# A change to a kernel

A Trainium2 kernel in raw Bass. Each change is traced through the code before it is run; then its result is given, and at the end why.

## The inputs

From the reference program:

~~~python
D_MODEL = 1024
BATCH = 1
SEQ = 512
DEPTH = 1
N_SUBLAYERS = 3
N_MOD = 3
D_FF = 2816
FFN_RES = 0.5
MLA_HEADS = 8
MLA_Q_LORA = 256
MLA_KV_LORA = 128
MLA_NOPE = 64
MLA_ROPE = 32
MLA_V = 64
MLA_THETA = 10000.0
Q_BLOCK = 128
DIL_PATTERNS = ((128, 1), (512, 4), (2048, 16))
N_DIL_GROUPS = 3
DIL_HEADS_PER_GROUP = 4
DIL_HEAD_DIM = 64
ROPE_THETA = 500000.0
ROPE_PART = DIL_HEAD_DIM // 4
DIL_QKV = 3 * N_DIL_GROUPS * DIL_HEADS_PER_GROUP * DIL_HEAD_DIM
IN_SPLITS = (MLA_Q_LORA, MLA_KV_LORA, MLA_ROPE, DIL_QKV, D_MODEL, D_MODEL)
D_IN = MLA_Q_LORA + MLA_KV_LORA + MLA_ROPE + DIL_QKV + 2 * D_MODEL
NORM_EPS = 1e-6
NEG_INF = -1e30
kernel_name = 'hybrid_mla_dilated_macaron_block'
_drawn_inputs = setup_inputs
def setup_inputs(seed: int = 0) -> dict:
    key = jax.random.key(seed)
    keys = jax.random.split(key, 25)
    f32 = jnp.float32
    def dense(k, shape, gain=1.0):
        return jax.random.normal(k, (DEPTH,) + shape, f32) * (gain * shape[0] ** -0.5)
    def gain_vec(k, dim):
        return 1.0 + 0.1 * jax.random.normal(k, (DEPTH, dim), f32)
    x = jax.random.normal(keys[0], (BATCH, SEQ, D_MODEL), f32)
    c = jax.random.normal(keys[1], (BATCH, D_MODEL), f32)
    positions = (jax.random.randint(keys[2], (BATCH, 1), 0, 2048, dtype=jnp.int32)
                 + jnp.arange(SEQ, dtype=jnp.int32)[None, :]).astype(jnp.int32)
    n_ada = N_SUBLAYERS * N_MOD * D_MODEL
    return {
        'x': x,
        'c': c,
        'positions': positions,
        'w_ada': dense(keys[3], (D_MODEL, n_ada), 0.5),
        'b_ada': 0.02 * jax.random.normal(keys[4], (DEPTH, n_ada), f32),
        'g_pre_ff1': gain_vec(keys[5], D_MODEL),
        'w_gate1': dense(keys[6], (D_MODEL, D_FF)),
        'w_up1': dense(keys[7], (D_MODEL, D_FF)),
        'w_down1': dense(keys[8], (D_FF, D_MODEL)),
        'g_post_ff1': gain_vec(keys[9], D_MODEL),
        'g_pre_mix': gain_vec(keys[10], D_MODEL),
        'w_in': dense(keys[11], (D_MODEL, D_IN)),
        'g_cq': gain_vec(keys[12], MLA_Q_LORA),
        'w_uq': dense(keys[13], (MLA_Q_LORA, MLA_HEADS * (MLA_NOPE + MLA_ROPE))),
        'g_ckv': gain_vec(keys[14], MLA_KV_LORA),
        'w_ukv': dense(keys[15], (MLA_KV_LORA, MLA_HEADS * (MLA_NOPE + MLA_V))),
        'w_o_mla': dense(keys[16], (MLA_HEADS * MLA_V, D_MODEL)),
        'w_o_dil': dense(keys[17], (DIL_HEADS_PER_GROUP * DIL_HEAD_DIM, D_MODEL)),
        'w_out': dense(keys[18], (D_MODEL, D_MODEL)),
        'g_post_mix': gain_vec(keys[19], D_MODEL),
        'g_pre_ff2': gain_vec(keys[20], D_MODEL),
        'w_gate2': dense(keys[21], (D_MODEL, D_FF)),
        'w_up2': dense(keys[22], (D_MODEL, D_FF)),
        'w_down2': dense(keys[23], (D_FF, D_MODEL)),
        'g_post_ff2': gain_vec(keys[24], D_MODEL),
    }
def setup_inputs(seed=0):
    import zlib
    import numpy as np
    out = dict(_drawn_inputs(seed))
    spreads = {}
    factors = {'g_post_ff1': 3.525, 'g_cq': 6.63, 'g_pre_ff2': 2.951, 'g_post_ff2': 3.625}
    for name, (base, spread) in spreads.items():
        noise = np.random.default_rng([zlib.crc32(name.encode()), seed]).standard_normal(out[name].shape)
        drawn = base * np.exp(spread * noise) if base else spread * noise
        out[name] = __import__('jax').numpy.asarray(drawn.astype(out[name].dtype))
    for name, factor in factors.items():
        out[name] = (out[name] * factor).astype(out[name].dtype)
    return out
~~~

## The kernel

This version passes the check below. Parts that the changes do not touch are left out, as marked.

~~~python
import math
from contextlib import ExitStack
import numpy as np
import concourse.bass as bass
from concourse import mybir
F32 = mybir.dt.float32
F32R = mybir.dt.float32r
I32 = mybir.dt.int32
ALU = mybir.AluOpType
ACT = mybir.ActivationFunctionType
AXIS = mybir.AxisListType
P = 128
# ... lines 13 to 16 left out
        self.engine, self.sem, self.n = engine, sem, 0
# ... lines 18 to 22 left out
def encoder_block(nc, ins, out):
    D = ins["x"].shape[2]
    T = ins["x"].shape[1]
    FF = ins["w_gate1"].shape[2]
    KD, KT, KF = D // P, T // P, FF // P
    QL = ins["g_cq"].shape[1]
    KVL = ins["g_ckv"].shape[1]
    NOPE, ROPE, VD = 64, 32, 64
    HM = ins["w_uq"].shape[2] // (NOPE + ROPE)
    HE = NOPE + ROPE
    MLA_SCALE = float(HE) ** -0.5
    G, HG, E = 3, 4, 64
    GW = HG * E
    DIL_SCALE = float(E) ** -0.5
    RP = E // 4
# ... lines 38 to 40 left out
    MM, MP = ROPE // 2, RP // 2
    DIL = 4
# ... lines 43 to 46 left out
    N_KV = N_LAT + KD // 2
# ... lines 48 to 50 left out
    N_V12 = N_D12 + KD
    N_MRG = N_V12 + KD // 2
    MRG = 11
    N_OUT = N_MRG + 2 * MRG
    N_GU2 = N_OUT + 2 * KD
    N_DN2 = N_GU2 + 2 * KF
# ... lines 57 to 63 stand in the diff
    DN_COUNT = (0, 2 * KF, 2 * KF + 2 * KD)
    Y_BANK = ((0, 4), (4, 0), (0, 4))
    def y_bank(d, t):
# ... lines 67 to 73 left out
    with ExitStack() as ctx:
        def sem(name):
            return ctx.enter_context(nc.semaphore(name))
        def sb(scope, name, shape, dt=F32):
            return scope.enter_context(nc.sbuf_tensor(name, shape, dt))
        dil_nm = sb(ctx, "dil_nm", [P, 2, 2, KT, 2])
        dil_z = sb(ctx, "dil_z", [P, 2, 2, KT, 2])
        x = sb(ctx, "x_resid", [P, KT, D])
        w_raw = sb(ctx, "w_raw", [P, RING, 1024])
        w_hi = sb(ctx, "w_hi", [P, RING, 1024], F32R)
        w_lo = sb(ctx, "w_lo", [P, RING, 1024], F32R)
# ... lines 85 to 92 stand in the diff
        RB_N = RB_CKV + 1
        col_a = sb(ctx, "col_a", [P, RA_N])
        col_b = sb(ctx, "col_b", [P, RB_N])
        cond = sb(ctx, "cond", [P, KD])
        ada_col = sb(ctx, "ada_col", [P, 9, KD])
        scale_col = sb(ctx, "scale_col", [P, 3, KD])
        gate_col = sb(ctx, "gate_col", [P, 3, KD])
        stat = sb(ctx, "stat", [P, 160])
        neg_half = sb(ctx, "neg_half", [P, 2])
# ... lines 102 to 113 stand in the diff
            u12 = sb(s, "u12", [P, 2, T])
            u0 = sb(s, "u0", [P, 2, T])
        with ExitStack() as s:
            q_nat = sb(s, "q_nat", [P, KT, HM * HE])
# ... lines 118 to 121 left out
            mq_hi = sb(s, "mq_hi", [P, 2, T], F32R)
            mq_lo = sb(s, "mq_lo", [P, 2, T], F32R)
# ... lines 124 to 136 left out
        with ExitStack() as s:
            qk12 = sb(s, "qk12", [P, KT, 2, 2 * GW])
            dq_hi = sb(s, "dq_hi", [P, 2, T], F32R)
            dq_lo = sb(s, "dq_lo", [P, 2, T], F32R)
            kz_hi = sb(s, "kz_hi", [P, 2, 2, T], F32R)
            kz_lo = sb(s, "kz_lo", [P, 2, 2, T], F32R)
            dpt_hi = sb(s, "dpt_hi", [P, KT, T], F32R)
# ... lines 144 to 156 stand in the diff
            upd = sb(s, "upd", [P, D])
            xn = sb(s, "xn", [P, D])
            h32 = sb(s, "h32", [P, 2, KD, P])
            a_hi = sb(s, "a_hi", [P, RING, 256], F32R)
            a_lo = sb(s, "a_lo", [P, RING, 256], F32R)
            with ExitStack() as s2:
                a_buf = sb(s2, "a_buf", [P, KF * T])
# ... lines 164 to 169 stand in the diff
                sg_b = sb(s2, "sg_b", [P, KT, T])
                mix_max = sb(s2, "mix_max", [P, T])
                mix = sb(s2, "mix", [P, 2, 4, T])
# ... lines 173 to 177 left out
        ps = ctx.enter_context(nc.psum_tensor("ps", [P, 8, 512], F32))
# ... lines 179 to 194 left out
        w_used = sem("w_used")
# ... lines 196 to 222 left out
        v12_half = sem("v12_half")
# ... lines 224 to 247 left out
        pv12_used = sem("pv12_used")
# ... lines 249 to 253 left out
        m_qk_hi = sem("m_qk_hi")
        m_qk_ready = sem("m_qk_ready")
# ... lines 256 to 267 left out
        d12_copied = sem("d12_copied")
        d12_rotated = sem("d12_rotated")
        v12_hi_ready = sem("v12_hi_ready")
        v12_ready = sem("v12_ready")
        kz_clear = sem("kz_clear")
        d_turned = sem("d_turned")
        d_qk_hi = sem("d_qk_hi")
        d_qk_ready = sem("d_qk_ready")
        d_scores = sem("d_scores")
        d_max = sem("d_max")
# ... lines 278 to 280 left out
        d_pt_ready = sem("d_pt_ready")
        pv0_used = sem("pv0_used")
        u_copied = sem("u_copied")
# ... lines 284 to 302 left out
        MU = HM * KT
        D_UNITS = [("local", p, a, t) for p in range(2) for a in range(2) for t in range(KT)] \
            + [("strided", p, 0, r) for p in range(2) for r in range(KT)]
        N_LOCAL = 4 * KT
        def chunks(t):
# ... lines 308 to 315 stand in the diff
        def w_shape(n):
            if N_LAT <= n < N_KV:
# ... lines 318 to 327 left out
        def pt_bank(v):
            kind, _, _, t = D_UNITS[v]
            if kind == "local":
                return ps[:, 5 + v % 2, 0:len(chunks(t)) * P].rearrange("p (c n) -> p c n", n=P)
            return ps[:, 5 + v % 2, :]
        def pt_free(v):
            if v < N_LOCAL:
                h, t = v // KT, v % KT
                return pv0_used, max(0, KT * (h - 1) + min(t + 2, KT)) if h else 0
            return (pv0_used, N_LOCAL) if v < N_LOCAL + KT else (pv12_used, v - N_LOCAL - KT + 1)
        def start_slot(j):
            return a_buf[:, j * D:(j + 1) * D] if j < STAGED else ada_raw[:, j % 4, :]
        block = ctx.enter_context(nc.Block())
        @block.sync
        def _(sp):
# ... lines 343 to 528 left out
        def _(act):
            own = Steps(act, act_own)
            copy, square = ACT.Copy, ACT.Square
# ... lines 532 to 541 left out
            def split_to(n):
                while split[0] <= min(n, N_END - 1):
                    split_block(split[0], split[0])
                    split[0] += 1
# ... lines 546 to 682 left out
            act.activation(col_a[:, :], ps[:, 0, 0:RA_N], copy).then_inc(cols_ready, 1)
# ... lines 684 to 688 left out
            act.activation(col_b[:, :], ps[:, 1, 0:RB_N], copy).then_inc(cols_ready, 1)
# ... lines 690 to 697 left out
            act.activation(sin_t[:, :, :], ang[:, 1, :, :], ACT.Sin).then_inc(trig_ready, 1)
            act.activation(cos_t[:, :, :], ang[:, 2, :, :], ACT.Sin).then_inc(trig_ready, 1)
# ... lines 700 to 702 left out
            def lat_evac(t):
                if t < 2:
                    act.wait_ge(lat_half, 1)
                else:
                    act.wait_ge(w_used, N_LAT + KD // 2)
                act.activation(lat[:, t, :], ps[:, t, 0:LAT], copy).then_inc(lat_copied, 1)
# ... lines 709 to 720 left out
            for z in range(2):
                act.activation(mk_hi[NOPE:HE, z, :].rearrange("p (t n) -> p t n", t=KT),
                               ps[NOPE:HE, 4:8, 3 * P:4 * P], copy).then_inc(krot_hi, 1)
            act.activation(c_hi[:, :, :], c_t[:, :, :], copy).then_inc(c_hi_ready, 1)
            for t in range(KT):
                if t < KT - 1:
                    act.wait_ge(mv_done, t + 1)
                else:
                    act.wait_ge(w_used, N_KV + 1)
                act.activation(mv_hi[:, t, :], ps[:, 4 + t, :], copy).then_inc(mv_hi_ready, 1)
            for t in range(KT):
                if t < KT - 1:
                    act.wait_ge(uq_done, t + 1)
                else:
                    act.wait_ge(w_used, N_UQ + 2)
# ... lines 736 to 753 stand in the diff
                    act.wait_ge(m_pt_done, v + 1)
                    if v >= 4:
# ... lines 756 to 759 left out
                if u < MU:
                    act.wait_ge(m_max, u + 1)
                    if u >= 3:
                        act.wait_ge(m_pt_done, u - 2)
# ... lines 764 to 770 stand in the diff
            split_to(N_D0 + 10)
            act.wait_ge(w_used, N_D0 + KD)
            for t in range(KT):
                act.activation(qk0[:, t, :], ps[:, 2 * t, :], copy).then_inc(d0_copied, 1)
# ... lines 775 to 783 stand in the diff
                if before:
                    act.wait_ge(d_scores, before)
                if i == 0:
                    act.wait_ge(kz_clear, 4)
                parts = [(dq_hi[:, g, :], ps[:, bank, :], DIL_SCALE)]
                parts += [(kz_hi[a * E:a * E + E, g, a, :], ps[a * E:a * E + E, bank + 1, :], 1.0) for a in range(2)]
                for dst, src, scale in parts:
                    if kind == "strided":
                        dst = dst.rearrange("p (r l) -> p r l", r=DIL)
                        src = src.rearrange("p (l r) -> p r l", r=DIL)
                    act.activation(dst, src, copy, scale=scale).then_inc(d_qk_hi, 1)
            def d_exp_unit(v):
                kind, p, a, t = D_UNITS[v]
                s = v % 3
                act.wait_ge(d_max, v + 1)
                if kind == "local":
                    w = len(chunks(t)) * P
                    act.activation(dp[:, s, 0:w], dp[:, s, 0:w], ACT.Exp, bias=dil_nm[:, 0, p, t, a:a + 1],
                                   accum_out=dil_z[:, 0, p, t, a:a + 1]).then_inc(d_exp, 1)
                else:
                    view = dp[:, s, :].rearrange("p (g a n) -> p a g n", g=2, a=2)
                    for b in range(2):
                        act.activation(view[:, b, :, :], view[:, b, :, :], ACT.Exp,
                                       bias=dil_nm[:, 1, p, t, b:b + 1],
                                       accum_out=dil_z[:, 1, p, t, b:b + 1]).then_inc(d_exp, 1)
            def d_pt_high(v):
                act.wait_ge(d_pt_done, v + 1)
                sem_, value = pt_free(v)
                if value:
                    act.wait_ge(sem_, value)
                act.activation(pt_view(dpt_hi, v), pt_bank(v), copy).then_inc(d_pt_hi, 1)
            def u_copy(i):
                if i < 4:
                    act.wait_ge(pv0_used, KT * (i + 1))
                    p, a = i // 2, i % 2
                    act.activation(u0[a * E:a * E + E, p, :], ps[a * E:a * E + E, 7, :], copy).then_inc(u_copied, 1)
                    return
                act.wait_ge(pv12_used, i - 3)
                p, r = (i - 4) // KT, (i - 4) % KT
                for a in range(2):
                    c = r % 2 * 256 + a * P
# ... lines 825 to 857 stand in the diff
                    o, i_ = mix[:, p, j, :], ps[:, 4 * p + j, :]
                    if j >= 2:
                        o = o.rearrange("p (l r) -> p r l", r=DIL)
                        i_ = i_.rearrange("p (r l) -> p r l", r=DIL)
                    act.activation(o, i_, copy).then_inc(mix_copied, 1)
            act.activation(om_hi[:, :, :], o_mla[:, :, :], copy).then_inc(om_hi_ready, 1)
# ... lines 864 to 868 left out
            for hf in range(2):
# ... lines 870 to 881 left out
                act.wait_ge(w_used, n + 4)
# ... lines 883 to 887 left out
                act.wait_ge(w_used, n + 8)
# ... lines 889 to 891 left out
                if hf == 0:
                    act.wait_ge(mixed, 2)
                    act.activation(od_hi[:, :, :], u12[:, :, :], copy).then_inc(od_hi_ready, 1)
# ... lines 895 to 904 left out
        def _(dve):
            own = Steps(dve, dve_own)
            split = [0]
            def split_block(n, s_n):
# ... lines 909 to 911 left out
                hi, lo = (ukv_hi[:, :], ukv_lo[:, :]) if s_n == N_KV else \
                    (w_hi[:, slot, 0:width], w_lo[:, slot, 0:width])
                dve.tensor_tensor(lo, w_raw[:, slot, 0:width], hi.bitcast(F32), ALU.subtract).then_inc(lo_ready, 1)
            def split_to(n):
                while split[0] <= min(n, N_END - 1):
                    split_block(split[0], split[0])
                    split[0] += 1
            def split_a(d, hf, c, s_c):
# ... lines 920 to 922 left out
                dve.tensor_tensor(a_lo[:, slot, :], src[:, bass.ds(c * T + hf * 256, 256)],
                                  a_hi[:, slot, :].bitcast(F32), ALU.subtract).then_inc(a_lo_ready, 1)
            def update(m):
                d, t = m // 4, m % 4
                dve.wait_ge(y_rms, m + 1)
                dve.wait_ge(g_ready, d + 1)
                if m:
                    dve.wait_ge(x_new, m)
                b = y_bank(d, t)
                own.mark(dve.scalar_tensor_tensor(upd[:, :], ps[:, b:b + 2, :].rearrange("p a b -> p (a b)"),
                                                  st_yr[:, m:m + 1], g_row[:, :], ALU.mult, ALU.mult))
                own.settle()
                dve.tensor_tensor(x[:, t, :], x[:, t, :], upd[:, :], ALU.add).then_inc(x_new, 1)
            def norm(m):
# ... lines 937 to 939 left out
                dve.tensor_scalar(xn[:, :], x[:, m % 4, :], st_xr[:, m:m + 1], None, ALU.mult).then_inc(xn_ready, 1)
# ... lines 941 to 951 left out
            def h_low(m):
                t = m % 4
                dve.wait_ge(h_hi_ready, m + 1)
                dve.tensor_tensor(h_lo[:, :, t * P:(t + 1) * P], h32[:, m % 2, :, :],
                                  h_hi[:, :, t * P:(t + 1) * P].bitcast(F32), ALU.subtract).then_inc(h_ready, 1)
            def add_start(v, k):
# ... lines 958 to 963 left out
                else:
                    dve.wait_ge(ada_added, j)
                    dve.scalar_tensor_tensor(acc[:, :], start_slot(j), cond[:, k:k + 1], acc[:, :],
                                             ALU.mult, ALU.add).then_inc(ada_added, 1)
# ... lines 968 to 1105 left out
            dve.scalar_tensor_tensor(scale_col[:, 0, :], ada_col[:, 1, :], 1.0, col_a[:, RA_G:RA_G + KD],
                                     ALU.add, ALU.mult).then_inc(first_scale_ready, 1)
# ... lines 1108 to 1144 left out
            dve.tensor_scalar(ang[:, 2, :, :], ang[:, 3, :, :], math.pi / 2, None, ALU.add).then_inc(sins_ready, 1)
# ... lines 1146 to 1179 left out
            dve.tensor_tensor(k_rot[:, :, NOPE + MM:HE], tmp[2], tmp[3], ALU.add).then_inc(krot_turned, 1)
# ... lines 1181 to 1187 left out
            for z in range(2):
                dve.tensor_tensor(mk_lo[NOPE:HE, z, :].rearrange("p (t n) -> p t n", t=KT),
                                  ps[NOPE:HE, 4:8, 3 * P:4 * P],
                                  mk_hi[NOPE:HE, z, :].rearrange("p (t n) -> p t n", t=KT).bitcast(F32),
                                  ALU.subtract).then_inc(krot_ready, 1)
# ... lines 1193 to 1201 left out
            qv = q_nat[:, :, :].rearrange("p t (h e) -> p t h e", e=HE)
            wide = [P, KT, HM, MM]
            dve.wait_ge(krot_turned, 1)
            rotate(qv[:, :, :, NOPE:NOPE + MM], qv[:, :, :, NOPE + MM:HE],
# ... lines 1206 to 1219 stand in the diff
                    dve.tensor_reduce(mla_nm[:, u:u + 1], ps[:, 2 + u % 3, :], AXIS.X, ALU.max, negate=True)\
                        .then_inc(m_max, 1)
                v = u - 1
                if 0 <= v < MU:
# ... lines 1224 to 1229 left out
                if 0 <= v < MU:
                    dve.wait_ge(m_pt_hi, v + 1)
                    dst = (slice(None), v // 2 % 2, slice(None), slice(v % 2 * P, v % 2 * P + P))
# ... lines 1233 to 1239 stand in the diff
                dve.tensor_tensor(v0_lo[:, t, :], ps[:, 2 * t + 1, 0:GW], v0_hi[:, t, :].bitcast(F32), ALU.subtract)\
                    .then_inc(v0_ready, 1)
            def rotate_dilated(view, t0, nt, heads, signal):
                sh = [P, nt, heads, MP]
                tmp = [rot_d[:, j, 0:nt * heads * MP].rearrange("p (t h e) -> p t h e", t=nt, h=heads)
                       for j in range(4)]
                c = cos_p[:, t0:t0 + nt, :].unsqueeze(2).broadcast_to(sh)
                s = sin_p[:, t0:t0 + nt, :].unsqueeze(2).broadcast_to(sh)
                rotate(view[:, :, :, 0:MP], view[:, :, :, MP:2 * MP], c, s, tmp, signal)
            dve.wait_ge(d0_copied, KT)
            for t in (0, 2):
                if t:
# ... lines 1252 to 1258 stand in the diff
                parts += [(kz_lo[a * E:a * E + E, g, a, :], ps[a * E:a * E + E, bank + 1, :],
                           kz_hi[a * E:a * E + E, g, a, :], False) for a in range(2)]
                dve.wait_ge(d_qk_hi, 3 * (i + 1))
                for dst, src, hi, scaled in parts:
                    if kind == "strided":
                        dst, hi = (y.rearrange("p (r l) -> p r l", r=DIL) for y in (dst, hi))
                        src = src.rearrange("p (l r) -> p r l", r=DIL)
                    if scaled:
                        dve.scalar_tensor_tensor(dst, src, DIL_SCALE, hi.bitcast(F32), ALU.mult, ALU.subtract)\
                            .then_inc(d_qk_ready, 1)
                    else:
                        dve.tensor_tensor(dst, src, hi.bitcast(F32), ALU.subtract).then_inc(d_qk_ready, 1)
            def d_max_unit(v):
# ... lines 1272 to 1276 left out
                if kind == "local":
# ... lines 1278 to 1283 left out
                    dve.tensor_reduce(dil_nm[:, 0, p, t, a:a + 1], dp[:, s, 0:w], AXIS.X, ALU.max, negate=True)\
                        .then_inc(d_max, 1)
                else:
# ... lines 1287 to 1291 left out
                    dve.tensor_reduce(dil_nm[:, 1, p, t, :],
                                      dp[:, s, :].rearrange("p (g a n) -> p a g n", g=2, a=2), AXIS.XY,
                                      ALU.max, negate=True).then_inc(d_max, 1)
            def d_pt_low(v):
                dve.wait_ge(d_pt_hi, v + 1)
                dve.tensor_tensor(pt_view(dpt_lo, v), pt_bank(v), pt_view(dpt_hi, v).bitcast(F32), ALU.subtract)\
# ... lines 1298 to 1335 stand in the diff
                for j, stat_ in enumerate((dil_nm, dil_z)):
                    flat = buf[:, 2 * j:2 * j + 2, :]
                    for s in range(2):
                        dve.tensor_copy(flat[:, s, :].rearrange("p (t a e) -> p t a e", t=KT, a=2, e=E),
                                        stat_[:, s, p, :, :].unsqueeze(3).broadcast_to([P, KT, 2, E]))\
                            .then_inc(mix_wide, 1)
            def mix_scales(p):
# ... lines 1343 to 1347 left out
                dve.tensor_tensor(mix[:, p, 0, :], mix_max[:, :], mix[:, p, 0, :], ALU.subtract).then_inc(mix_diff, 1)
                dve.tensor_tensor(mix[:, p, 2, :], mix_max[:, :], mix[:, p, 2, :], ALU.subtract).then_inc(mix_diff, 1)
            def mix_outputs(p):
                dve.wait_ge(mix_exp, 2 * (p + 1))
                dve.wait_ge(u_copied, 4 + 4 * KT)
# ... lines 1353 to 1363 left out
                dve.tensor_tensor(u12[:, p, :], u12[:, p, :], z12, ALU.mult).then_inc(mixed, 1)
            for hf in range(2):
# ... lines 1366 to 1384 left out
                dve.wait_ge(w_used, n + 10)
                dve.wait_ge(ga_ready, KT * (hf + 1))
                for t in range(KT):
                    dve.tensor_tensor(sg_a[:, t, :], sg_a[:, t, :], ps[:, om + t, :], ALU.mult).then_inc(om_added, 1)
# ... lines 1389 to 1394 left out
                dve.wait_ge(w_used, n + 11)
# ... lines 1396 to 1406 left out
        def _(pe):
            def product(dst, a, b, start, stop, **kw):
                (a_h, a_l), (b_h, b_l) = a, b
                pe.matmul(dst, a_h, b_h, start=start, stop=False, **kw)
                pe.matmul(dst, a_h, b_l, start=False, stop=False, **kw)
                return pe.matmul(dst, a_l, b_h, start=False, stop=stop, **kw)
# ... lines 1413 to 1415 left out
            def w(n, a, b):
                return w_hi[:, n % RING, a:b], w_lo[:, n % RING, a:b]
            def h(k, tokens):
                return h_hi[:, k, tokens], h_lo[:, k, tokens]
            def arrived(n):
                pe.wait_ge(lo_ready, n + 1)
# ... lines 1422 to 1478 left out
            def down(d):
# ... lines 1480 to 1491 left out
                def last_chunks(c0):
                    for t in range(2):
                        for c in (c0, c0 + 1):
# ... lines 1495 to 1501 left out
                            if t:
                                i.then_inc(w_used, 1)
# ... lines 1504 to 1540 left out
            turn(ps[:, 0, 0:RA_N], rows_a[0:RA_N, :]).then_inc(rows_turned, 1)
# ... lines 1542 to 1544 left out
            turn(ps[:, 1, 0:RB_N], rows_b[0:RB_N, :]).then_inc(rows_turned, 1)
# ... lines 1546 to 1554 left out
            for half in range(2):
# ... lines 1556 to 1559 left out
                for b in range(KD // 2):
# ... lines 1561 to 1568 left out
                    if half:
                        i.then_inc(w_used, 1)
                if half == 0:
                    i.then_inc(lat_half, 1)
            for t in range(KT):
# ... lines 1574 to 1578 left out
                turn(ps[0:HE, 4 + t, 3 * P:4 * P], k_rot[:, t, :]).then_inc(lat_turned, 1)
# ... lines 1580 to 1583 left out
            for t in range(KT):
# ... lines 1585 to 1587 left out
                i.then_inc(mv_done if t < KT - 1 else w_used, 1)
            arrived(N_UQ + 1)
            for t in range(KT):
                if t == 2:
                    pe.wait_ge(mv_ready, KT)
                for k in range(2):
# ... lines 1594 to 1596 left out
                    if t == KT - 1:
                        i.then_inc(w_used, 1)
                if t < KT - 1:
                    i.then_inc(uq_done, 1)
            def m_operands(hd):
                if hd == 0:
                    pe.wait_ge(q_rotated, 1)
                else:
                    pe.wait_ge(m_qk_ready, 2 * hd)
                for t in range(KT):
                    turn(ps[0:HE, 0, t * P:(t + 1) * P], q_nat[:, t, hd * HE:(hd + 1) * HE])
                product(ps[:, 1, :], tuple(y[:, hd * P:(hd + 1) * P] for y in (ukv_hi, ukv_lo)),
                        tuple(y[:, 2, :] for y in (c_hi, c_lo)), True, True).then_inc(m_turned, 1)
            def m_values(j):
# ... lines 1611 to 1614 left out
                for c in range(KT):
                    i = product(ps[:, 7, half * 256:half * 256 + 256],
                                tuple(y[:, c, hd // 2 * P:(hd // 2 + 1) * P] for y in (mv_hi, mv_lo)),
# ... lines 1618 to 1624 stand in the diff
                    hd, t = u // KT, u % KT
                    pe.wait_ge(m_qk_ready, 2 * hd + 2)
                    if u >= 3:
                        pe.wait_ge(m_exp, u - 2)
                    product(ps[:, 2 + u % 3, :], tuple(y[0:HE, hd % 2, t * P:(t + 1) * P] for y in (mq_hi, mq_lo)),
                            tuple(y[0:HE, hd % 2, :] for y in (mk_hi, mk_lo)), True, True).then_inc(m_scores, 1)
                v = u - 3
                if 0 <= v < MU:
                    pe.wait_ge(m_normed, v + 1)
                    if v >= 2:
                        pe.wait_ge(m_pt_ready, v - 1)
# ... lines 1636 to 1642 stand in the diff
                n = N_D0 + k
                arrived(n)
                if k == 0:
                    pe.wait_ge(m_out_copied, HM)
# ... lines 1647 to 1650 left out
                i.then_inc(w_used, 1)
            for k in range(KD):
# ... lines 1653 to 1661 left out
                i.then_inc(w_used, 1)
            def d_operands(i):
                kind, g, p, bank, _ = PREP[i]
                if kind == "local":
# ... lines 1666 to 1673 stand in the diff
                            src = qk0[:, t, m * GW + p * P:m * GW + (p + 1) * P]
                        else:
                            src = qk12[:, t, m, g * GW + p * P:g * GW + (p + 1) * P]
                        j = turn(ps[:, bank + m, t * P:(t + 1) * P], src)
                j.then_inc(d_turned, 1)
            def d_scores_unit(v):
# ... lines 1680 to 1685 stand in the diff
                    c = chunks(t)
                    cols = slice(c[0] * P, (c[-1] + 1) * P)
                    product(ps[:, bank, 0:len(c) * P], tuple(y[:, p, t * P:(t + 1) * P] for y in (dq_hi, dq_lo)),
                            tuple(y[:, p, a, cols] for y in (kz_hi, kz_lo)), True, True).then_inc(d_scores, 1)
                    return
                for g in range(2):
                    pe.wait_ge(d_qk_ready, 3 * (2 * p + g + 3))
                    i = product(ps[:, bank, g * 256:(g + 1) * 256].rearrange("p (a n) -> p a n", a=2),
                                tuple(y[:, g, t * P:(t + 1) * P] for y in (dq_hi, dq_lo)),
                                tuple(y[:, g, :, t * P:(t + 1) * P] for y in (kz_hi, kz_lo)), True, True)
                i.then_inc(d_scores, 1)
            def d_turn_unit(v):
                kind, _, _, t = D_UNITS[v]
                n = len(chunks(t)) if kind == "local" else 4
# ... lines 1700 to 1705 stand in the diff
            def d_values(v):
                kind, p, a, t = D_UNITS[v]
                pe.wait_ge(d_pt_ready, v + 1)
                if kind == "local":
                    for kc in pv0_steps(t):
                        q = chunks(kc)
                        cols = slice(q[0] * P, (q[-1] + 1) * P)
                        if kc == 0 and v >= KT:
                            pe.wait_ge(u_copied, v // KT)
                        product(ps[:, 7, cols], tuple(y[:, kc, p * P:(p + 1) * P] for y in (v0_hi, v0_lo)),
                                tuple(y[:, kc, cols] for y in (dpt_hi, dpt_lo)), kc == 0, kc == KT - 1,
# ... lines 1717 to 1764 stand in the diff
                for j, src in enumerate((0, 2, 1, 3)):
                    for t in range(KT):
# ... lines 1767 to 1775 left out
            for hf in range(2):
                n = N_MRG + hf * MRG
                ga, gb, om, od = M_BANKS[hf]
                for m, bank in ((0, ga), (1, gb)):
# ... lines 1780 to 1785 left out
                    for b in range(KD // 2):
# ... lines 1787 to 1794 left out
                        i.then_inc(w_used, 1)
                pe.wait_ge(ga_ready, KT * (hf + 1))
                pe.wait_ge(om_ready, 1)
                for b in range(2):
# ... lines 1799 to 1804 left out
                    i.then_inc(w_used, 1)
# ... lines 1806 to 1812 left out
                i.then_inc(w_used, 1)
# ... lines 1814 to 1830 left out
~~~

## The check

Each version is built for the chip and then run in the instruction-level simulator with its race detector on. The run must end, and the outputs must be finite and agree with the reference within bounds. A version can fail by a data race, a semaphore race, a deadlock, NaN or inf, wrong values, a read of memory that it has not written, or a refusal by the build. The simulator fills memory that was never written with NaN and refuses most reads of bytes that still belong to an earlier tile.

## Change 1, to the kernel above

~~~diff
--- before.py
+++ after.py
@@ -57,7 +57,7 @@
     N_END = N_DN2 + 2 * KF
     RING = 4
     LEAD = 2
-    TOP_WORDS = 22264
+    TOP_WORDS = 23032
     GU_BASE = (N_GU1, N_GU2)
     DN_BASE = (N_DN1, N_OUT, N_DN2)
     DN_CHUNKS = (KF, KD, KF)
@@ -85,8 +85,6 @@
         h_hi = sb(ctx, "h_hi", [P, KD, T], F32R)
         h_lo = sb(ctx, "h_lo", [P, KD, T], F32R)
         ident = sb(ctx, "ident", [P, P])
-        rows_a = sb(ctx, "rows_a", [P, P])
-        rows_b = sb(ctx, "rows_b", [P, P])
         RA_B, RA_C, RA_G = 0, 9 * KD, 10 * KD
         RA_N = 13 * KD
         RB_GP, RB_CQ, RB_CKV = 0, 3 * KD, 3 * KD + QL // P
@@ -102,12 +100,10 @@
         pos_i = sb(ctx, "pos_i", [P, KT], I32)
         pos_f = sb(ctx, "pos_f", [P, KT])
         inv_freq = sb(ctx, "inv_freq", [P, MM + MP])
-        ang = sb(ctx, "ang", [P, 4, KT, MM + MP])
         cos_t = sb(ctx, "cos_t", [P, KT, MM + MP])
         sin_t = sb(ctx, "sin_t", [P, KT, MM + MP])
         mask0 = sb(ctx, "mask0", [P, 3, P])
         mask12 = sb(ctx, "mask12", [P, 2, P])
-        residue = sb(ctx, "residue", [P, P])
         with ExitStack() as s:
             sb(s, "below_the_top", [P, TOP_WORDS])
             o_mla = sb(s, "o_mla", [P, HM // 2, T])
@@ -144,13 +140,15 @@
             dpt_lo = sb(s, "dpt_lo", [P, KT, T], F32R)
             dp = sb(s, "dil_p", [P, 3, T])
             rot_d = sb(s, "rot_d", [P, 4, 4 * HG * MP])
+            v0_hi = sb(s, "v0_hi", [P, KT, GW], F32R)
+            v0_lo = sb(s, "v0_lo", [P, KT, GW], F32R)
+            v12b_hi = sb(s, "v12b_hi", [P, 2, 2 * GW], F32R)
+            v12b_lo = sb(s, "v12b_lo", [P, 2, 2 * GW], F32R)
             with ExitStack() as s2:
                 qk0 = sb(s2, "qk0", [P, KT, 2 * GW])
-                v0_hi = sb(s2, "v0_hi", [P, KT, GW], F32R)
-                v0_lo = sb(s2, "v0_lo", [P, KT, GW], F32R)
             with ExitStack() as s2:
-                v12_hi = sb(s2, "v12_hi", [P, KT, 2 * GW], F32R)
-                v12_lo = sb(s2, "v12_lo", [P, KT, 2 * GW], F32R)
+                v12a_hi = sb(s2, "v12a_hi", [P, 2, 2 * GW], F32R)
+                v12a_lo = sb(s2, "v12a_lo", [P, 2, 2 * GW], F32R)
         g_row = sb(ctx, "g_row", [P, D])
         with ExitStack() as s:
             junk = sb(s, "junk", [P, D])
@@ -164,6 +162,10 @@
                 silu = sb(s2, "silu", [P, 2, T])
                 ada_raw = sb(s2, "ada_raw", [P, 4, D])
                 ada_acc = sb(s2, "ada_acc", [P, D])
+                rows_a = sb(s2, "rows_a", [P, P])
+                rows_b = sb(s2, "rows_b", [P, P])
+                ang = sb(s2, "ang", [P, 4, KT, MM + MP])
+                residue = sb(s2, "residue", [P, P])
             with ExitStack() as s2:
                 m_t = sb(s2, "m_t", [P, KD * T])
                 sg_a = sb(s2, "sg_a", [P, KT, T])
@@ -308,8 +310,16 @@
             return range(max(0, t - 1), min(KT, t + 2))
         def pv0_steps(t):
             return [] if t == 0 else [t - 1] if t < KT - 1 else [t - 1, t]
-        PREP = [("local", 0, 0, 0, 0), ("local", 1, 1, 0, 0), ("strided", 0, 0, 4, 8), ("strided", 1, 0, 6, 16),
-                ("strided", 0, 1, 0, 20), ("strided", 1, 1, 0, 20)]
+        PREP = [("local", 0, 0, 0, 0), ("local", 1, 1, 5, 0), ("strided", 0, 0, 0, 8), ("strided", 1, 0, 3, 16),
+                ("strided", 0, 1, 0, 20), ("strided", 1, 1, 2, 20)]
+        PREP_AT = {1: (1,), 11: (2,), 16: (3,), 20: (4, 5)}
+        ROTATE_AT = (3, 5, 7, 9)
+        V12_PRODUCTS = {v: range(2 * v - 2, 2 * v) for v in range(1, 9)}
+        V12_PRODUCTS.update({v: range(16 + 3 * (v - 13), min(32, 19 + 3 * (v - 13))) for v in range(13, 19)})
+        V12_COPIES = {10: (0, 1), 19: (2, 3)}
+        def v12(r):
+            hi, lo = ((v12a_hi, v12a_lo), (v12b_hi, v12b_lo))[r // 2]
+            return hi[:, r % 2, :], lo[:, r % 2, :]
         STAGED = KF * T // D
         M_BANKS = ((0, 4, 0, 4), (4, 0, 4, 0))
         G_BANK = (2, 0, 2)
@@ -736,18 +746,21 @@
                 act.activation(q_nat[:, t, :].rearrange("p (a b) -> p a b", a=2), ps[:, 2 * t:2 * t + 2, 0:384],
                                copy).then_inc(q_copied, 1)
             split_to(N_D0 + 3)
-            def m_operands(h):
+            def m_query(h):
                 z = h % 2
                 act.wait_ge(m_turned, h + 1)
                 if h >= 2:
                     act.wait_ge(m_scores, KT * (h - 1))
                 act.activation(mq_hi[0:HE, z, :], ps[0:HE, 0, :], copy, scale=MLA_SCALE).then_inc(m_qk_hi, 1)
+            def m_key(h):
+                z = h % 2
                 act.activation(mk_hi[0:NOPE, z, :], ps[0:NOPE, 1, :], copy).then_inc(m_qk_hi, 1)
             def m_out_copy(h):
                 act.wait_ge(m_pv, 2 * h + 2)
                 a = h % 2 * VD
                 act.activation(o_mla[a:a + VD, h // 2, :], ps[a:a + VD, 7, :], copy).then_inc(m_out_copied, 1)
-            m_operands(0)
+            m_query(0)
+            m_key(0)
             for u in range(MU + 4):
                 v = u - 3
                 if 0 <= v < MU:
@@ -764,7 +777,9 @@
                     act.activation(mp[:, u % 3, :], ps[:, 2 + u % 3, :], ACT.Exp, bias=mla_nm[:, u:u + 1],
                                    accum_out=mla_z[:, u:u + 1]).then_inc(m_exp, 1)
                 if u % KT == 1 and u // KT + 1 < HM:
-                    m_operands(u // KT + 1)
+                    m_query(u // KT + 1)
+                if u % KT == 2 and u // KT + 1 < HM:
+                    m_key(u // KT + 1)
                 if u >= 8 and u % KT == 0:
                     m_out_copy(u // KT - 2)
             m_out_copy(HM - 1)
@@ -775,9 +790,10 @@
                 act.activation(v0_hi[:, t, :], ps[:, 2 * t + 1, 0:GW], copy).then_inc(v0_hi_ready, 1)
             split_to(N_V12 + 2)
             act.wait_ge(w_used, N_D12 + KD)
-            for t in range(KT):
+            def d12_copy(t):
                 act.activation(qk12[:, t, :, :], ps[:, 2 * t:2 * t + 2, :], copy).then_inc(d12_copied, 1)
-            split_to(N_V12 + 3)
+            d12_copy(0)
+            d12_copy(1)
             def d_operands(i):
                 kind, g, _, bank, before = PREP[i]
                 act.wait_ge(d_turned, i + 1)
@@ -825,33 +841,28 @@
                     o = u12[a * E:a * E + E, p, :].rearrange("p (l r) -> p r l", r=DIL)[:, r, :]
                     act.activation(o, ps[a * E:a * E + E, 7, c:c + P], copy).then_inc(u_copied, 1)
             d_operands(0)
-            for v in range(N_LOCAL + 4):
-                if v == 2:
-                    d_operands(1)
-                if 0 <= v - 3 < N_LOCAL:
-                    d_pt_high(v - 3)
-                if v < N_LOCAL:
-                    d_exp_unit(v)
-                if v >= 8 and v % KT == 0:
-                    u_copy(v // KT - 2)
-            u_copy(3)
-            d_operands(2)
-            d_operands(3)
-            split_to(N_MRG + 2)
-            act.wait_ge(w_used, N_V12 + 4)
-            for t in range(KT):
-                act.activation(v12_hi[:, t, :], ps[:, t, :], copy).then_inc(v12_hi_ready, 1)
-            split_to(N_MRG + 3)
-            for v in range(N_LOCAL, len(D_UNITS) + 4):
-                if v == 20:
-                    d_operands(4)
-                    d_operands(5)
-                if N_LOCAL <= v - 3 < len(D_UNITS):
+            d12_copy(2)
+            d12_copy(3)
+            split_to(N_V12 + 3)
+            for v in range(len(D_UNITS) + 5):
+                for i in PREP_AT.get(v, ()):
+                    d_operands(i)
+                if 0 <= v - 3 < len(D_UNITS):
                     d_pt_high(v - 3)
                 if v < len(D_UNITS):
                     d_exp_unit(v)
-                if N_LOCAL <= v - 4 < len(D_UNITS):
-                    u_copy(v - 4 - N_LOCAL + 4)
+                for r in V12_COPIES.get(v, ()):
+                    if r < 2:
+                        act.wait_ge(v12_half, 1)
+                    else:
+                        act.wait_ge(w_used, N_V12 + 4)
+                    act.activation(v12(r)[0], ps[:, r % 2, :], copy).then_inc(v12_hi_ready, 1)
+                if v in (8, 12, 16, 20):
+                    u_copy(v // KT - 2)
+                if v - 5 >= N_LOCAL:
+                    u_copy(v - 5 - N_LOCAL + 4)
+                if 20 < v < 25:
+                    split_to(N_MRG + v - 21)
             for p in range(2):
                 act.wait_ge(mix_spread, p + 1)
                 for j in range(4):
@@ -1206,14 +1217,18 @@
                    cos_m.unsqueeze(2).broadcast_to(wide), sin_m.unsqueeze(2).broadcast_to(wide),
                    [rot_m[:, j, :].rearrange("p (t h e) -> p t h e", t=KT, h=HM) for j in range(4)], q_rotated)
             split_to(N_D0 + 3)
-            def m_operands(h):
+            def m_query(h):
+                z = h % 2
+                dve.wait_ge(m_qk_hi, 2 * h + 1)
+                dve.scalar_tensor_tensor(mq_lo[0:HE, z, :], ps[0:HE, 0, :], MLA_SCALE, mq_hi[0:HE, z, :].bitcast(F32),
+                                         ALU.mult, ALU.subtract).then_inc(m_qk_ready, 1)
+            def m_key(h):
                 z = h % 2
                 dve.wait_ge(m_qk_hi, 2 * h + 2)
-                dve.scalar_tensor_tensor(mq_lo[0:HE, z, :], ps[0:HE, 0, :], MLA_SCALE, mq_hi[0:HE, z, :].bitcast(F32),
-                                         ALU.mult, ALU.subtract).then_inc(m_qk_ready, 1)
                 dve.tensor_tensor(mk_lo[0:NOPE, z, :], ps[0:NOPE, 1, :], mk_hi[0:NOPE, z, :].bitcast(F32),
                                   ALU.subtract).then_inc(m_qk_ready, 1)
-            m_operands(0)
+            m_query(0)
+            m_key(0)
             for u in range(MU + 4):
                 if u < MU:
                     dve.wait_ge(m_scores, u + 1)
@@ -1233,7 +1248,9 @@
                     dve.tensor_tensor(mpt_lo[dst], ps[:, 5 + v % 2, :].rearrange("p (c n) -> p c n", c=KT),
                                       mpt_hi[dst].bitcast(F32), ALU.subtract).then_inc(m_pt_ready, 1)
                 if u % KT == 1 and u // KT + 1 < HM:
-                    m_operands(u // KT + 1)
+                    m_query(u // KT + 1)
+                if u % KT == 2 and u // KT + 1 < HM:
+                    m_key(u // KT + 1)
             split_to(N_D0 + 10)
             for t in range(KT):
                 dve.wait_ge(v0_hi_ready, t + 1)
@@ -1252,7 +1269,6 @@
                     dve.wait_ge(d0_rotated, 1)
                 rotate_dilated(qk0[:, t:t + 2, :].rearrange("p t (h e) -> p t h e", e=E), t, 2, 2 * HG, d0_rotated)
             split_to(N_V12 + 2)
-            split_to(N_V12 + 3)
             def d_operands(i):
                 kind, g, _, bank, _ = PREP[i]
                 parts = [(dq_lo[:, g, :], ps[:, bank, :], dq_hi[:, g, :], True)]
@@ -1298,38 +1314,29 @@
                     .then_inc(d_pt_ready, 1)
             dve.wait_ge(kz_clear, 4)
             d_operands(0)
-            v12n = qk12[:, :, :, :].rearrange("p t m (h e) -> p t (m h) e", e=E)
-            for v in range(N_LOCAL + 4):
-                if v == 2:
-                    d_operands(1)
-                if v < N_LOCAL:
+            qk12_heads = qk12[:, :, :, :].rearrange("p t m (h e) -> p t (m h) e", e=E)
+            split_to(N_V12 + 3)
+            for v in range(len(D_UNITS) + 5):
+                for i in PREP_AT.get(v, ()):
+                    d_operands(i)
+                if v < len(D_UNITS):
                     d_max_unit(v)
-                if 0 <= v - 3 < N_LOCAL:
+                if 0 <= v - 3 < len(D_UNITS):
                     d_pt_low(v - 3)
-                if v in (4, 8, 10, 12):
-                    t = (4, 8, 10, 12).index(v)
+                if v in ROTATE_AT:
+                    t = ROTATE_AT.index(v)
                     if t == 0:
                         dve.wait_ge(d12_copied, KT)
                         dve.wait_ge(d0_rotated, 2)
                     else:
                         dve.wait_ge(d12_rotated, t)
-                    rotate_dilated(v12n[:, t:t + 1, :, :], t, 1, 4 * HG, d12_rotated)
-            d_operands(2)
-            d_operands(3)
-            split_to(N_MRG + 2)
-            for t in range(KT):
-                dve.wait_ge(v12_hi_ready, t + 1)
-                dve.tensor_tensor(v12_lo[:, t, :], ps[:, t, :], v12_hi[:, t, :].bitcast(F32), ALU.subtract)\
-                    .then_inc(v12_ready, 1)
-            split_to(N_MRG + 3)
-            for v in range(N_LOCAL, len(D_UNITS) + 4):
-                if v == 20:
-                    d_operands(4)
-                    d_operands(5)
-                if v < len(D_UNITS):
-                    d_max_unit(v)
-                if N_LOCAL <= v - 3 < len(D_UNITS):
-                    d_pt_low(v - 3)
+                    rotate_dilated(qk12_heads[:, t:t + 1, :, :], t, 1, 4 * HG, d12_rotated)
+                for r in V12_COPIES.get(v, ()):
+                    dve.wait_ge(v12_hi_ready, r + 1)
+                    hi, lo = v12(r)
+                    dve.tensor_tensor(lo, ps[:, r % 2, :], hi.bitcast(F32), ALU.subtract).then_inc(v12_ready, 1)
+                if 20 < v < 25:
+                    split_to(N_MRG + v - 21)
             dve.wait_ge(d_exp, N_LOCAL + 2 * (len(D_UNITS) - N_LOCAL))
             dve.wait_ge(pv12_used, 2 * KT)
             for p, buf in enumerate((sg_a, sg_b)):
@@ -1618,7 +1625,7 @@
                                 tuple(y[:, j % 2, c, :] for y in (mpt_hi, mpt_lo)), c == 0, c == KT - 1)
                 i.then_inc(m_pv, 1)
             m_operands(0)
-            for u in range(MU + 4):
+            for u in range(MU + 5):
                 if u % KT == 1 and u // KT + 1 < HM:
                     m_operands(u // KT + 1)
                 if u < MU:
@@ -1636,7 +1643,7 @@
                     for c in range(KT):
                         i = turn(ps[:, 5 + v % 2, c * P:(c + 1) * P], mp[:, v % 3, c * P:(c + 1) * P])
                     i.then_inc(m_pt_done, 1)
-                v = u - 4
+                v = u - 5
                 if v >= 0 and v % 2:
                     m_values(v // 2)
             for k in range(KD):
@@ -1666,8 +1673,8 @@
                     pe.wait_ge(d0_rotated, 2)
                 else:
                     pe.wait_ge(d12_rotated, KT)
-                if i in (1, 4, 5):
-                    pe.wait_ge(d_qk_ready, 3 * i)
+                pe.wait_ge(*((d12_copied, 1), (d12_copied, KT), (v12_ready, 2), (d_max, 15), (v12_ready, 4),
+                             (d_max, 20))[i])
                 for m in range(2):
                     for t in range(KT):
                         if kind == "local":
@@ -1680,6 +1687,8 @@
                 kind, p, a, t = D_UNITS[v]
                 if v >= 3:
                     pe.wait_ge(d_max, v - 2)
+                else:
+                    pe.wait_ge(d12_copied, 3)
                 bank = 2 + v % 3
                 if kind == "local":
                     pe.wait_ge(d_qk_ready, 3 * (p + 1))
@@ -1700,6 +1709,8 @@
                 pe.wait_ge(d_exp, v + 1 if v < N_LOCAL else N_LOCAL + 2 * (v - N_LOCAL + 1))
                 if v >= 2:
                     pe.wait_ge(d_pt_ready, v - 1)
+                else:
+                    pe.wait_ge(d_qk_ready, 6)
                 for c in range(n):
                     i = turn(ps[:, 5 + v % 2, c * P:(c + 1) * P], dp[:, v % 3, c * P:(c + 1) * P])
                 i.then_inc(d_pt_done, 1)
@@ -1717,48 +1728,41 @@
                                 skip_group_check=True).then_inc(pv0_used, 1)
                     return
                 wv = v - N_LOCAL
+                pe.wait_ge(v12_ready, t + 1)
                 pe.wait_ge(u_copied, 4 + 2 * wv)
                 for g in range(2):
                     i = product(ps[:, 7, t % 2 * 256:(t % 2 + 1) * 256],
-                                tuple(y[:, t, g * GW + p * P:g * GW + (p + 1) * P] for y in (v12_hi, v12_lo)),
+                                tuple(y[:, g * GW + p * P:g * GW + (p + 1) * P] for y in v12(t)),
                                 tuple(y[:, wv % KT, g * 256:(g + 1) * 256] for y in (dpt_hi, dpt_lo)),
                                 g == 0, g == 1)
                 i.then_inc(pv12_used, 1)
-            pe.wait_ge(d12_copied, KT)
+            def v12_product(m):
+                k, r = m % 16 // 2, m // 16 * 2 + m % 2
+                n = N_V12 + k // 2
+                if m < 16:
+                    arrived(n)
+                if m == 0:
+                    pe.wait_ge(d_qk_ready, 3)
+                if m == 16:
+                    pe.wait_ge(d_qk_ready, 9)
+                i = product(ps[:, r % 2, :], h(k, slice(r, T, DIL)), w(n, k % 2 * 512, (k % 2 + 1) * 512),
+                            k == 0, k == KD - 1)
+                if m == 15:
+                    i.then_inc(v12_half, 1)
+                if m >= 16 and m % 4 == 3:
+                    i.then_inc(w_used, 1)
             d_operands(0)
-            for v in range(N_LOCAL + 4):
-                if v == 2:
-                    d_operands(1)
-                if v < N_LOCAL:
-                    d_scores_unit(v)
-                if 0 <= v - 3 < N_LOCAL:
-                    d_turn_unit(v - 3)
-                if v - 4 >= 0:
-                    d_values(v - 4)
-            pe.wait_ge(u_copied, 4)
-            pe.wait_ge(d_pt_ready, N_LOCAL)
-            d_operands(2)
-            d_operands(3)
-            for b in range(KD // 2):
-                n = N_V12 + b
-                arrived(n)
-                for kk in range(2):
-                    k = 2 * b + kk
-                    for r in range(KT):
-                        i = product(ps[:, r, :], h(k, slice(r, T, DIL)), w(n, kk * 512, (kk + 1) * 512),
-                                    k == 0, k == KD - 1)
-                i.then_inc(w_used, 1)
-            pe.wait_ge(v12_ready, KT)
-            for v in range(N_LOCAL, len(D_UNITS) + 4):
-                if v == 20:
-                    d_operands(4)
-                    d_operands(5)
+            for v in range(len(D_UNITS) + 5):
+                for i in PREP_AT.get(v, ()):
+                    d_operands(i)
+                for m in V12_PRODUCTS.get(v, ()):
+                    v12_product(m)
                 if v < len(D_UNITS):
                     d_scores_unit(v)
-                if N_LOCAL <= v - 3 < len(D_UNITS):
+                if 0 <= v - 3 < len(D_UNITS):
                     d_turn_unit(v - 3)
-                if v - 4 >= N_LOCAL:
-                    d_values(v - 4)
+                if v - 5 >= 0:
+                    d_values(v - 5)
             pe.wait_ge(u_copied, 4 + 4 * KT)
             for p, buf in enumerate((sg_a, sg_b)):
                 pe.wait_ge(mix_wide, 4 * (p + 1))
~~~

### Trace

1. Hunks in order.
 - TOP_WORDS 22264→23032.
 - rows_a, rows_b, ang and residue move into the early FF scope.
 - v0 and the new v12b become scope-wide; v12a shares space with qk0.
 - PREP banks become 0, 5, 0, 3, 0, 2; PREP_AT, ROTATE_AT, V12_PRODUCTS, V12_COPIES and `v12(r)` are new.
 - ACT and DVE split MLA `m_operands` into m_query and m_key.
 - ACT splits d12_copy around `d_operands(0)` and merges the two dilated loops, with u_copy at 8, 12, 16, 20 and then at v-5.
 - DVE gets the same merge.
 - PE delays m_values to u-5, gives d_operands a wait tuple, adds waits in the score, turn and value units, interleaves v12 products in banks 0 and 1, and delays d_values to v-5.

2. Space. The removed words are 128+128+4·4·24+128 = 768, equal to the TOP_WORDS growth. The dilated scope holds qk12 4096, dq 2048, kz 4096, dpt 4096, dp 1536 and rot_d 512, which is 16384. v0 2048, v12b 2048 and max(qk0, v12a) 2048 make 22528, below 23032. The fit closes.

3. Aliases. v12a overlays qk0. The last qk0 read is PE `d_operands(1)` at v=1. ACT waits d_turned 2 in its own `d_operands(1)` before it writes v12a at v=10, so the write is ordered. The early FF scope adds up to 24576 words before rows_a, so rows_a, ang and residue lie over o_mla and u12, which are written much later than the setup that uses them. Some setup lines are left out.

4. MLA split. Does a head's key reach the scores in time? At u=1 PE turns head 1; ACT and DVE do m_query(1) at u=1 and m_key(1) at u=2. Scores at u=4 wait `m_qk_ready, 2 * hd + 2` = 4, which m_key(1) supplies. PE head 2 at u=5 waits 4 before rewriting banks 0 and 1. m_values(0) is at u=6 and pt unit 4 at u=7. The last, m_values(15), falls at u=36, inside `range(MU + 5)`. m_out_copy(h) at u=4h+8 needs m_values(2h+1), also issued at u=4h+8. The sequence closes, apart from the left-out waits in m_values.

5. Dilated start. PE `d_operands(0)` writes banks 0 and 1 after d12_copied 1. Units 0, 1 and 2 write banks 2, 3 and 4 after d12_copied 3, which frees banks 0 to 5. `d_operands(1)` writes banks 5 and 6 after d12_copied 4. The turns of units 0 and 1 into banks 5 and 6 wait d_qk_ready 6, so those reads are finished. ACT gives copies 0 and 1, `d_operands(0)`, then copies 2 and 3, with no cycle.

6. Banks 0 and 1. v12 m=0 waits d_qk_ready 3, so DVE and, through d_qk_hi, ACT are done. m=15 at v=8 raises v12_half. ACT copies r=0, 1 at v=10, and DVE raises v12_ready to 2. PE `d_operands(2)` at v=11 waits exactly that. m=16 at v=13 waits d_qk_ready 9. V12_PRODUCTS 13 to 18 cover m=16..31, and w_used rises at m=19, 23, 27, 31. The hand-over closes.

7. `d_operands(3)` at v=16, PREP `("strided", 1, 0, 3, 16)`: the turns write banks 3 and 4. The wait is d_max 15. Unit 13 used bank 2+13%3=3 and unit 14 used bank 4, so the turns start on free banks. ACT then reads `ps[:, bank, :]`, bank 3, into dq_hi; DVE reads bank 3 again for dq_lo after d_qk_hi 12.
 Which PE instruction writes bank 3 next? In the same iteration come m=25, 26, 27 (banks 0 and 1, no waits), then `d_scores_unit(16)`. Its bank is 2+16%3 = 3, the same bank.
 Its waits: d_max v-2 = 14, already passed. Unit 16 is strided, p=0. The g=0 pass waits `3 * (2 * p + g + 3)` = 9, already met by preparation 2. Its product then writes ps[:, 3, 0:256]. The wait for 12, which covers preparation 3's reads, comes only at g=1, after that write.
 So nothing orders the g=0 write behind ACT's and DVE's reads of bank 3. ACT's d_turned 4 and d_scores 16 only order the reads after the turns and unit 15. This is an unordered write against reads of the same bytes, and of the same bank and quadrants. The Trainium skill's PSUM page says such an overlap is not arbitrated and raises a collision.

8. The other late preparation: PREP 5 uses banks 2 and 3 at v=20 after d_max 20, which covers units 18 (bank 2) and 19 (bank 3). Unit 20 writes bank 4, and its g=1 wait of 18 stands before unit 21 writes bank 2. Only preparation 3 has the overlap.

9. Progress with d_values moved to v-5. Can ACT pass v=19? `d_pt_high(16)` takes pt_free(16) = (pv0_used, 16). The sixteenth increment belongs to unit 15, and PE issues `d_values(15)` at v=20. At v=20 PE first runs `d_operands(4)`, which waits (v12_ready, 4). DVE gives that only after ACT's v12 copies of r=2, 3 at v=19, and ACT places them after `d_pt_high(16)`. DVE at v=19 is also held in `d_pt_low(16)` on d_pt_hi 17.
 The circle is ACT on pv0_used 16, PE on v12_ready 4, DVE on ACT. No other instruction raises pv0_used, so it holds for every schedule: a deadlock, reached at v=19/20.
 Earlier trips do move: pt_high(4) at v=7 needs pv0_used 2 from unit 2, issued by PE at v=7, and u_copy(0) at v=8 needs unit 3, issued at v=8.

10. Two faults stand. The bank 3 write at v=16 is unordered with its readers in the wait graph whatever the timing, and it is reached three iterations before the engines stop. The circle at v=19/20 is equally certain but later. The run should be refused first for the unordered PSUM access between PE's unit 16 scores and the ACT/DVE reads of preparation 3. If the detector lets that pair through, the run would hang instead.

Verdict before the run: it fails with a data race (chance of passing: 2 in 100).

### Result

The version failed with a data race.

~~~text
PsumBankConflict: PSUM bank conflict (core 0): Activation READ(ps) and the earlier PE WRITE(ps) both use PSUM bank 3, partitions 0-31, and nothing orders them: the earlier instruction is PE instruction #3084 and engine Activation is only synchronized with PE instructions through #3072.
Prior Instruction I-7040 :  PE Matmult out=[dt.float32@ps_set+1536:[[4096, 128], [1, 256]]] in=[dt.float32r@kz_hi_set:[[2048, 128], [512, 2], [1, 128]], dt.float32r@dq_lo_set:[[1024, 128], [1, 128]]] start_tensor_calc=False stop_tensor_calc=True tile_size=(128, 128) tile_position=(0, 0) 
Current Instruction I-1869 : ACT Activation wait:S[d_scores]>=16 out=[dt.float32r@dq_hi_set+512:[[1024, 128], [1, 512]]] in=[dt.float32@ps_set+1536:[[4096, 128], [1, 4], [4, 128]], 0, 0.125, 0] func=ActivationFunctionType.Copy  update:S[d_qk_hi]++1
~~~

## Trying a fix

Step 7 found it: PE #3084, unit 16's g=0 write, passes at count 9 while preparation 3's bank 3 read is pending. Both passes need `d_qk_ready` 12. Step 9's circle also needs residues 2 and 3 copied at 18, and `d_values(15)` before `d_scores_unit(20)`.

~~~diff
--- before.py
+++ after.py
@@ -317,5 +317,5 @@
         V12_PRODUCTS = {v: range(2 * v - 2, 2 * v) for v in range(1, 9)}
         V12_PRODUCTS.update({v: range(16 + 3 * (v - 13), min(32, 19 + 3 * (v - 13))) for v in range(13, 19)})
-        V12_COPIES = {10: (0, 1), 19: (2, 3)}
+        V12_COPIES = {10: (0, 1), 18: (2, 3)}
         def v12(r):
             hi, lo = ((v12a_hi, v12a_lo), (v12b_hi, v12b_lo))[r // 2]
@@ -1699,5 +1699,5 @@
                     return
                 for g in range(2):
-                    pe.wait_ge(d_qk_ready, 3 * (2 * p + g + 3))
+                    pe.wait_ge(d_qk_ready, 3 * (2 * p + 4))
                     i = product(ps[:, bank, g * 256:(g + 1) * 256].rearrange("p (a n) -> p a n", a=2),
                                 tuple(y[:, g, t * P:(t + 1) * P] for y in (dq_hi, dq_lo)),
@@ -1758,10 +1758,10 @@
                 for m in V12_PRODUCTS.get(v, ()):
                     v12_product(m)
+                if v - 5 >= 0:
+                    d_values(v - 5)
                 if v < len(D_UNITS):
                     d_scores_unit(v)
                 if 0 <= v - 3 < len(D_UNITS):
                     d_turn_unit(v - 3)
-                if v - 5 >= 0:
-                    d_values(v - 5)
             pe.wait_ge(u_copied, 4 + 4 * KT)
             for p, buf in enumerate((sg_a, sg_b)):
~~~

Count 12 puts both engines' bank 3 reads before unit 16. Copies at 18 need only product 31, so preparation 4 passes. `d_scores_unit(20)` also waits for preparations that ACT reaches after `pv0_used` 16; `d_values(15)` ahead of it breaks that second leg. Its `d_pt_ready` 16 comes from iteration 18. Left-out loads and the reused space behind `v12b` and `rows_a` remain the risk, a modest one. Chance of passing: 80 in 100.

The patched version passed the check.

The pass confirms that the three hunks together end the race and let the run finish; no run tested one alone, none showed step 9's circle, and a chip was not used. The patch cures the fault. It gives up overlap: g=0 waits for preparation 3, and `d_values` comes before the same iteration's scores, keeping less of the delay. For the circle, `pt_free` could instead ask unit 16 for 13: unit 13 has t = 1, and `pv0_steps(1)` gives `[0]`, the last local use of part 0. That assumes that `pt_view`, which is left out, gives unit 16 only part 0.

## Why change 1 failed

The deciding rule is in the message and on the Trainium skill's PSUM page: two engines on one bank and quadrant must be ordered, so the first write of a unit, not its second pass, has to wait for the reads. In the first kernel preparation 3 used banks 6 and 7, which unit 16's scores do not touch, so the same wait sufficed.

On a chip. A chip could give wrong values, depending on timing: the page says colliding reads mostly get wrong data, and the write can also replace the operands. Chip effect not run.

The trace in hindsight. Step 7 decided it, and the result settles the race. Step 3 is false in "lie over o_mla and u12": `g_row` takes 1024 words before that scope, so with stack placement, as the scopes imply, rows_a starts at 25600, past o_mla's end at 25080; the overlay is u12 and u0. Its ordering of setup use rested partly on left-out lines, as did the m_values waits in step 4. Step 9's circle recounts correctly but was not run, since the race stopped first. It also has a second leg that the step does not name: `d_scores_unit(20)` waits for preparations 4 and 5, which ACT reaches after `d_pt_high(16)`. Moving the copies alone would leave it; the patched version breaks both legs.

To carry over. When operand preparation is moved into PSUM banks that rotating score units also use, check that the first write of the next unit in that bank, not merely a later pass of it, is ordered, directly or through other waits, after every read that the other engines make of that bank for the preparation.
